# A change to a kernel

A Trainium2 kernel in raw Bass. Each change is traced through the code before it is run; then its result is given, and at the end why.

## The inputs

From the reference program:

~~~python
D_MODEL = 1024
BATCH = 1
SEQ = 2048
DEPTH = 2
DEC_BATCH = 8
DEC_SEQ = 4
PAST_LEN = 1024
PAGE_SIZE = 128
N_A_LAYERS = DEPTH // 2
N_B_LAYERS = DEPTH - N_A_LAYERS
D_A = 2 * D_MODEL
POOL_WINDOWS = (2, 4, 8, 16)
N_POOL_GROUPS = len(POOL_WINDOWS)
G_A = D_A // N_POOL_GROUPS
POOL_BUF = max(POOL_WINDOWS) - 1
N_HEADS = 8
HEAD_DIM = D_MODEL // N_HEADS // 2
KD = 2 * HEAD_DIM
VD = 2 * HEAD_DIM
D_B = N_HEADS * VD
Q_BLOCK = 128
SCALE = HEAD_DIM ** -0.5
EPS = 1e-6
kernel_name = 'yoco_pool_diffattn_decode_step'
_drawn_inputs = setup_inputs
def setup_inputs(seed: int = 0) -> dict:
    key = jax.random.key(seed)
    ks = jax.random.split(key, 32)
    n_pages = PAST_LEN // PAGE_SIZE
    n_used = DEC_BATCH * n_pages
    n_pool = (n_used * 5) // 4
    nrm = jax.random.normal
    f32 = jnp.float32
    page_table = jax.random.permutation(ks[0], n_pool)[:n_used].astype(jnp.int32).reshape(DEC_BATCH, n_pages)
    return {
        'x_prompt': nrm(ks[1], (BATCH, SEQ, D_MODEL), f32),
        'x_sample': nrm(ks[2], (DEC_BATCH, DEC_SEQ, D_MODEL), f32),
        'cache_k': nrm(ks[3], (n_pool, PAGE_SIZE, N_HEADS, KD), f32),
        'cache_v': nrm(ks[4], (n_pool, PAGE_SIZE, N_HEADS, VD), f32),
        'state_pool': nrm(ks[5], (N_A_LAYERS, DEC_BATCH, POOL_BUF, D_A), f32),
        'page_table': page_table,
        'norm_a_g': 1.0 + 0.02 * nrm(ks[6], (N_A_LAYERS, D_MODEL), f32),
        'w_in_a': nrm(ks[7], (N_A_LAYERS, D_MODEL, 2 * D_A), f32) * D_MODEL ** -0.5,
        'w_map_a': nrm(ks[8], (N_A_LAYERS, N_POOL_GROUPS, G_A, G_A), f32) * G_A ** -0.5,
        'scale_a': 1.0 + 0.02 * nrm(ks[9], (N_A_LAYERS, D_A), f32),
        'w_out_a': nrm(ks[10], (N_A_LAYERS, D_A, D_MODEL), f32) * D_A ** -0.5,
        'norm_kv_g': 1.0 + 0.02 * nrm(ks[11], (D_MODEL,), f32),
        'w_kv': nrm(ks[12], (D_MODEL, N_HEADS * (KD + VD)), f32) * D_MODEL ** -0.5,
        'norm_b_g': 1.0 + 0.02 * nrm(ks[13], (N_B_LAYERS, D_MODEL), f32),
        'w_in_b': nrm(ks[14], (N_B_LAYERS, D_MODEL, 2 * D_B), f32) * D_MODEL ** -0.5,
        'lambda_q1': 0.1 * nrm(ks[15], (N_B_LAYERS, HEAD_DIM), f32),
        'lambda_k1': 0.1 * nrm(ks[16], (N_B_LAYERS, HEAD_DIM), f32),
        'lambda_q2': 0.1 * nrm(ks[17], (N_B_LAYERS, HEAD_DIM), f32),
        'lambda_k2': 0.1 * nrm(ks[18], (N_B_LAYERS, HEAD_DIM), f32),
        'subln_g': 1.0 + 0.02 * nrm(ks[19], (N_B_LAYERS, VD), f32),
        'w_out_b': nrm(ks[20], (N_B_LAYERS, D_B, D_MODEL), f32) * D_B ** -0.5,
        'norm_f_g': 1.0 + 0.02 * nrm(ks[21], (D_MODEL,), f32),
    }
def setup_inputs(seed=0):
    import zlib
    import numpy as np
    out = dict(_drawn_inputs(seed))
    spreads = {}
    factors = {'norm_a_g': 2.753,
     'scale_a': 5.222,
     'norm_kv_g': 2.834,
     'norm_b_g': 5.712,
     'lambda_q1': 2.794,
     'lambda_k1': 3.835,
     'lambda_q2': 2.983,
     'lambda_k2': 6.024,
     'subln_g': 8.0,
     'norm_f_g': 2.721}
    for name, (base, spread) in spreads.items():
        noise = np.random.default_rng([zlib.crc32(name.encode()), seed]).standard_normal(out[name].shape)
        drawn = base * np.exp(spread * noise) if base else spread * noise
        out[name] = __import__('jax').numpy.asarray(drawn.astype(out[name].dtype))
    for name, factor in factors.items():
        out[name] = (out[name] * factor).astype(out[name].dtype)
    return out
~~~

## The kernel

This version passes the check below. Parts that the changes do not touch are left out, as marked.

~~~python
import math
from contextlib import ExitStack
import numpy as np
import concourse.bass as bass
from concourse import mybir
ALU = mybir.AluOpType
ACT = mybir.ActivationFunctionType
F32 = mybir.dt.float32
F32R = mybir.dt.float32r
I32 = mybir.dt.int32
AX_X = mybir.AxisListType.X
ds = bass.ds
P = 128
EPS = 1e-6
class Chain:
    def __init__(self, engine, sem, base, steps=None):
        self.engine, self.sem, self.base, self.n, self.steps = engine, sem, base, 0, steps
    def done(self, instruction):
# ... lines 19 to 27 left out
class Memory:
    def __init__(self, nc, ctx, part):
        self.nc, self.ctx, self.part, self.sems, self.held = nc, ctx, part, [], ExitStack()
    def sb(self, name, shape, dt=F32):
        return self.ctx.enter_context(self.nc.sbuf_tensor(f"{self.part}_{name}", shape, dt))
    def ps(self, name, shape, dt=F32):
        return self.ctx.enter_context(self.nc.psum_tensor(f"{self.part}_{name}", shape, dt))
    def sem(self, name):
        s = self.held.enter_context(self.nc.semaphore(f"{self.part}_{name}"))
        self.sems.append(s)
        return s
    def block(self):
        return self.ctx.enter_context(self.nc.Block())
    def clear(self, engine, part=slice(None)):
        for s in self.sems[part]:
            engine.sem_clear(s)
    def clear_all(self):
        with self.nc.Block() as block:
            @block.gpsimd
            def _(pool):
                self.clear(pool, slice(0, None, 5))
            @block.scalar
            def _(act):
                self.clear(act, slice(1, None, 5))
            @block.vector
            def _(dve):
                self.clear(dve, slice(2, None, 5))
            @block.tensor
            def _(pe):
                self.clear(pe, slice(3, None, 5))
            @block.sync
            def _(sp):
                self.clear(sp, slice(4, None, 5))
# ... lines 61 to 69 left out
class Norm:
    def __init__(self, m, blocks, ident, place, slots, junk, small, banks, gain, width, first_in=None, joined=None, ready=False):
        self.ready = ready
        self.joined, self.joined_in = joined, m.sem("norm_joined_in") if joined else None
        self.blocks, self.ident, self.place, self.slots, self.junk = blocks, ident, place, slots, junk
        self.banks, self.gain, self.width = banks, gain, width
# ... lines 76 to 82 stand in the diff
    def slot(self, b):
        return self.slots[b % len(self.slots)]
    def load(self, sp, b):
        src, n = self.blocks[b]
        ring = len(self.slots)
        if b >= ring:
            sp.wait_ge(self.turned, 2 * (b - ring + 1))
        if b == 0 and self.joined:
            row, more = self.joined
            sp.dma_start(self.slot(b)[row:n, :], more).then_inc(self.joined_in, 16)
            n = row
        sp.dma_start(self.slot(b)[0:n, :], src).then_inc(self.x_in[b % ring], 16)
        if b == 0 and self.gain:
            sp.dma_start(self.gain[0], self.gain[1].partition_broadcast(P)).then_inc(self.gain_in, 16)
    def square(self, act, b):
        if b == 0 and self.ready:
            act.sem_inc(self.summed, 1)
            return
        n = self.blocks[b][1]
        ring = len(self.slots)
        act.wait_ge(self.x_in[b % ring], 16 * (b // ring) + 16)
# ... lines 104 to 110 left out
    def root(self, act, b):
        if b == 0 and self.ready:
            act.sem_inc(self.rooted, 1)
# ... lines 114 to 120 left out
    def clear(self, dve):
        dve.memset(self.ss[:, :], 0.0).then_inc(self.cleared, 1)
    def average(self, dve, b):
        if b == 0 and self.ready:
            dve.sem_inc(self.averaged, 1)
# ... lines 126 to 131 left out
    def apply(self, dve, b):
        if b == 0 and self.ready:
            dve.sem_inc(self.inverted, 1)
            dve.sem_inc(self.scaled, 1)
# ... lines 136 to 172 left out
    def low(self, dve, b):
# ... lines 174 to 185 left out
class PoolLayer:
    def __init__(self, nc, ctx, D, K, even, parts, blocks, block_at):
        self.nc, self.ctx, self.D, self.K, self.parts = nc, ctx, D, K, parts
        m = self.m = Memory(nc, ctx, "pool")
        self.KC = KC = D["w_in_a"].shape[1] // P
        NG = D["w_map_a"].shape[1]
# ... lines 192 to 206 left out
        HD = D["lambda_q1"].shape[1]
# ... lines 208 to 213 left out
        R, S = parts[-1][2], D["x_prompt"].shape[1]
        self.blocks = [(blocks[-1][0], 2 * R), *blocks]
        self.block_at = [(-1, 0), *block_at]
        self.turn_banks = []
        self.norm = Norm(m, self.blocks, K["ident"], self.place, banks=self.turn_banks, slots=rows,
                         junk=m.sb("junk", [P, KC * P]), small=m.sb("stats", [P, -(-4 * len(self.blocks) // P) * P]),
                         gain=(gain[:, :], D["norm_a_g"][0]), width=KC * P, joined=(R, D["x_prompt"][0, S - R:S, :]))
    def place(self, b):
# ... lines 222 to 225 left out
    def load_w(self, sp, kind, q):
        g = q % self.NG
        src = self.columns(self.D["w_mix"], g * self.GA) if kind == "u" else self.columns(
            self.D["w_in_a"][0], self.DA + g * self.GA)
        sp.dma_start(self.wst[kind][:, :, :], src).then_inc(self.w_in_sem[kind], 16)
    def raw(self, g):
        return self.wst["uz"[g % 2]]
    def load_raw(self, sp, g, ks=slice(None)):
        first = g == 0 and ks.start == 0
        src = self.columns(self.D["w_in_a"][0], g * self.GA)
        sp.dma_start(self.raw(g)[:, ks, :], src[:, ks, :]).then_inc(self.raw_in[self.NG if first else g], 16)
    def load_map(self, sp, g):
        src = self.D["w_map_a"][0][g:g + 1].rearrange("o (k p) n -> p (o k) n", p=P)
        sp.dma_start(self.wmap[g % 2][:, :, :], src).then_inc(self.map_in[g % 2], 16)
    def run(self, nxt):
        nc, D, K, parts = self.nc, self.D, self.K, self.parts
        m, norm = self.m, self.norm
        KC, DA, NG, GA, GC = self.KC, self.DA, self.NG, self.GA, self.GC
        PN = len(parts)
        R = parts[-1][2]
# ... lines 246 to 254 left out
        NBLK = len(self.blocks)
# ... lines 256 to 412 left out
        def _(pool):
            ident, win = K["ident"], K["win"]
            pool.memset(ident[:, :], 0.0).then_inc(ident_made, 1)
# ... lines 416 to 429 left out
        def _(act):
# ... lines 431 to 480 left out
            def take(n):
# ... lines 482 to 485 left out
                if kind == "z":
                    if k >= 2:
                        act.wait_ge(taken_dve, k - 1)
                    N, NCH, CW = chunks(kind, p)
# ... lines 490 to 498 left out
                before = K["zeros"] if p == 0 else K["carry"][(p - 1) % 2]
# ... lines 500 to 541 left out
        def _(dve):
# ... lines 543 to 611 left out
            def gate(n):
                p, g, q, i, kind, j = at(n)
                k = q * GC + j
                N = parts[p][1]
# ... lines 616 to 642 left out
            def norm_step(b, step):
# ... lines 644 to 649 left out
                elif step == 2 and b == 0:
                    for i in range(2):
                        dve.wait_ge(norm.hi, i + 1)
                        dve.sem_inc(norm.lo, 1)
# ... lines 654 to 682 left out
        def _(pe):
# ... lines 684 to 704 left out
            def rows_step(g, k):
# ... lines 706 to 724 left out
                if k == 4:
# ... lines 726 to 728 left out
                    pe.transpose(ut_bank, urow[:, 0:P], K["ident"][:, :]).then_inc(u_turned, 1)
# ... lines 730 to 738 left out
                if k == 7:
                    pe.wait_ge(m_copied, g + 1)
                    pe.transpose(ut_bank, mrow[:, :], K["ident"][:, :]).then_inc(m_turned, 1)
# ... lines 742 to 752 left out
            for n in range(NT):
# ... lines 754 to 763 left out
                _, NCH, CW = chunks(kind, p)
# ... lines 765 to 774 left out
class OutLayer:
    def __init__(self, nc, ctx, D, full, rest, rows_x, early):
        self.nc, self.ctx, self.D, self.full, self.rest, self.rows_x = nc, ctx, D, full, rest, rows_x
        w = D["w_out_a"][0]
        self.KC, self.N = w.shape[0] // P, w.shape[1]
# ... lines 780 to 784 left out
        self.gst = [early[:, g0 + i * n:g0 + (i + 1) * n].rearrange("p (k n) -> p k n", k=self.KC) for i in range(2)]
# ... lines 786 to 797 left out
    def run(self, nxt, before):
        nc, D, m = self.nc, self.D, self.m
        full, rest, rows_x, KC, N, LK = self.full, self.rest, self.rows_x, self.KC, self.N, self.LK
        wst, gst, w_sem, g_sem, load_g = self.wst, self.gst, self.w_sem, self.g_sem, self.load_g
# ... lines 802 to 807 stand in the diff
        acc = [m.ps(f"acc{i}", [P, N]) for i in range(2)]
        gs = m.sb("g_sample", [P, KC, rest])
        xr = m.sb("x_sample", [P, QN])
        sample_acc = m.ps("sample_acc", [P, QN])
        x_sem, out_sem = ([m.sem(f"{n}{i}") for i in range(2)] for n in ("x_in", "out"))
        row, row_stats, junk = nxt.slots[0], m.sb("row_stats", [P, 4]), self.gst[0][:, :, :].rearrange("p k n -> p (k n)")
# ... lines 814 to 825 left out
        def _(sp):
# ... lines 827 to 854 left out
            nxt.load_w(sp, 0)
            step(0, 1, True, True)
            sp.wait_ge(sample_added, 1)
            for j in range(CG):
                sp.dma_start(D["x1"][full * P:full * P + rest, j * QN:(j + 1) * QN], xr[j * rest:(j + 1) * rest, :]
# ... lines 860 to 862 left out
                step(i, 1, True, True)
            step(pairs - 2, 0, False, True)
# ... lines 865 to 874 stand in the diff
                act.wait_ge(g_sem[s], 16 * i + 16)
                if not (isinstance(i, int) and i == 0):
# ... lines 877 to 890 left out
            act.wait_ge(nxt.row_sem, 16)
            act.wait_ge(g_lo, full)
            act.activation(junk[:, 0:N], row[:, :], ACT.Square, accum_out=row_stats[:, 0:1]).then_inc(row_squared, 1)
# ... lines 894 to 896 left out
        def _(dve):
# ... lines 898 to 927 left out
            dve.tensor_scalar(row_stats[:, 1:2], row_stats[:, 0:1], 1.0 / N, EPS, ALU.mult, ALU.add).then_inc(row_mean, 1)
# ... lines 929 to 973 left out
class Project:
    def __init__(self, nc, ctx, D, K, early, slot, parts, blocks, block_at, gains):
        self.nc, self.ctx, self.D, self.K, self.parts, self.blocks, self.block_at = nc, ctx, D, K, parts, blocks, block_at
        self.gains = gains
        m = self.m = Memory(nc, ctx, "proj")
        self.KC = D["w_kv"].shape[0] // P
# ... lines 980 to 983 left out
        n = self.KC * self.CN
# ... lines 985 to 991 stand in the diff
        src = kd[1].rearrange("(k p) n -> p k n", p=P)[:, :, c0:c0 + self.CN]
        sp.dma_start(self.wst[w % 2][:, :, :], src).then_inc(self.w_sem[w % 2], 16)
    def place(self, b):
        p, col = self.block_at[b]
        return (*self.x[p % 2], col) if col < self.CN else (*self.rest, 0)
    def run(self, even, nxt, before):
        nc, D, K, m, parts, blocks, KC, CN = self.nc, self.D, self.K, self.m, self.parts, self.blocks, self.KC, self.CN
        units, gains, wst, w_sem = self.units, self.gains, self.wst, self.w_sem
        CT = CN // P
        PN, NUN = len(parts), len(units)
        R = parts[-1][2]
# ... lines 1003 to 1008 left out
        NBLK = len(blocks)
        odd = [m.sb(f"odd_x_{n}", [P, KC, CN], F32R) for n in ("hi", "lo")]
        self.x += [even, odd]
# ... lines 1012 to 1017 stand in the diff
        acc = [m.ps(f"acc{i}", [P, CN]) for i in range(NS)]
        self.turn_banks += [m.ps(f"turn{i}", [P, KC // 2, P]) for i in range(2)]
        key_bank = m.ps("turn_keys", [P, CT, P])
# ... lines 1021 to 1028 stand in the diff
            m.sem(n) for n in ("hi", "lo", "mm", "taken_act", "taken_dve", "k_turned", "t_hi", "t_lo", "x_sample_made"))
        block = m.block()
        first_block = [min(b for b, (q, _) in enumerate(self.block_at) if q == p) for p in range(PN)] + [NBLK]
# ... lines 1032 to 1045 left out
        for n in range(len(steps)):
# ... lines 1047 to 1049 left out
            plan.append((stores[s], last_k[s]))
# ... lines 1051 to 1061 left out
        def wait_taken(eng, n):
            if kind(n) == "z":
                eng.wait_ge(taken_act, by_act[n + 1])
            else:
# ... lines 1066 to 1076 stand in the diff
        def norm_block(p, u):
            if p + 1 == PN or not 1 <= u <= first_block[p + 2] - first_block[p + 1]:
# ... lines 1079 to 1081 left out
        def _(sp):
            def store_turned(n):
# ... lines 1084 to 1087 left out
                for part, t in (("hi", th), ("lo", tl)):
                    dst = D[f"{name}T_{part}"]
# ... lines 1090 to 1095 left out
            def store_rows(n):
# ... lines 1097 to 1107 left out
                if name in "kv":
                    dst = D[name + "_prompt"][r0:r0 + rn, cols]
# ... lines 1110 to 1118 stand in the diff
                if b == 0 and w + 2 < NWU:
                    sp.wait_ge(lo, (w + 1) * KC)
# ... lines 1121 to 1123 left out
                if b == 0:
                    c = norm_block(p, u + 1)
                    if c is not None:
                        norm.load(sp, c)
                if p == PN - 1 and u == NUN // 2 + 1 and b == 0:
                    done = max(d for x, d in t_index.items() if steps[x][0] < p or steps[x][1] < NUN // 2)
                    for s in range(NR):
                        sp.wait_ge(t_out[s], 32 * len(range(s, done + 1, NR)))
                    sp.wait_ge(mm, step_at[PN - 1, 0, order[PN - 1][0]])
                    sp.wait_ge(norm.turned, 2 * NBLK)
                    nxt.first_loads(sp)
                if transposed(n):
                    store_turned(n)
                else:
                    store_rows(n)
# ... lines 1139 to 1148 stand in the diff
            stored, last = plan[n]
            if stored:
# ... lines 1151 to 1158 left out
        def _(act):
# ... lines 1160 to 1182 left out
            split(0, range(KC // 2, KC))
            norm.high(act, 1)
# ... lines 1185 to 1190 stand in the diff
                    split(w + 1, PIECES[b])
                if kind(n) == "z":
# ... lines 1193 to 1207 left out
        def _(dve):
# ... lines 1209 to 1219 left out
            def turned_low(n):
# ... lines 1221 to 1225 left out
                if transposed(n):
                    dve.wait_ge(t_lo, d + 1)
                    dve.sem_inc(taken_dve, 1)
            norm.clear(dve)
            norm.scale(dve, 0)
            norm.scale(dve, 1)
            norm.low(dve, 0)
            split(0, range(0, KC // 2))
            norm.scale(dve, 2)
            split(0, range(KC // 2, KC))
            norm.low(dve, 1)
# ... lines 1237 to 1242 stand in the diff
                    split(w + 1, PIECES[b])
                if transposed(n):
                    turned_low(n)
                elif kind(n) != "z":
# ... lines 1247 to 1255 left out
                if c is not None and b == 3:
                    norm.low(dve, c)
                    if c == NBLK - 1:
# ... lines 1259 to 1317 left out
QUAD = 4
class FirstHead:
# ... lines 1320 to 1326 stand in the diff
        self.kk = tile[:, 0:2 * S].rearrange("p (c s) -> p c s", c=2)
        self.qx = tile[:, 2 * S:4 * S].rearrange("p (c s) -> p c s", c=2)
        self.sem = self.m.sem("in")
    def first_loads(self, sp):
        HD = self.HD
        for name, dst, top, bottom in (("kT", self.kk, "hi", "lo"), ("qT", self.qx, "lo", "hi")):
            for part, rows in ((top, slice(0, HD)), (bottom, slice(HD, P))):
# ... lines 1334 to 1340 stand in the diff
        pool.iota(self.dist, [[1, S]], base=P - S, channel_multiplier=-1).then_inc(made, 1)
        pool.wait_ge(made, 1)
# ... lines 1343 to 1346 left out
class FirstPages:
    def __init__(self, nc, ctx, D, S, R, H, kp, vp):
        self.D, self.S, self.R, self.H = D, S, R, H
        NB, self.NPG = D["page_table"].shape
        m = self.m = Memory(nc, ctx, "pages")
        self.kp, self.vp = (t[:, :].rearrange("p (g n) -> p g n", g=self.NPG) for t in (kp, vp))
        self.table = m.sb("table", [1, NB * self.NPG], I32)
        self.qrow, self.krow = m.sb("q_rows", [R, H * P]), m.sb("k_rows", [R, H * P])
        self.tab_in, self.row_in = m.sem("tab_in"), m.sem("row_in")
        self.k_in, self.v_in = ([m.sem(f"{n}_in{i}") for i in range(self.NPG)] for n in "kv")
        self.V_FIRST = self.NPG // 2
    def first_rows(self, sp):
        sp.dma_start(self.table[:, :], self.D["page_table"].rearrange("(o b) g -> o (b g)", o=1)).then_inc(self.tab_in, 16)
        sp.dma_start(self.qrow[:, :], self.D["q_rows"][self.S:self.S + self.R, :]).then_inc(self.row_in, 16)
        sp.dma_start(self.krow[:, :], self.D["k_sample"]).then_inc(self.row_in, 16)
    def load(self, sp, name, b, g):
        cache, dst, sem = {"k": (self.D["cache_k"], self.kp, self.k_in), "v": (self.D["cache_v"], self.vp, self.v_in)}[name]
        n = sp.value_load(self.table[0:1, ds(b * self.NPG + g, 1)], min_val=0, max_val=cache.shape[0] - 1)
        sp.dma_start(dst[:, g, :], cache[ds(n, 1), :, :, :].rearrange("o p h d -> (o p) (h d)")).then_inc(sem[g], 16)
def attention(nc, D, K, S, H, head0, early, slot, nxt, before):
    NB = S // P
    HD = K["HD"]
# ... lines 1369 to 1373 left out
    NX, NG = 6, 5
    NSC, NAT = 3, 4
# ... lines 1376 to 1388 left out
    def group(u, g):
        j, far = blocks_of(u)
        near = -(-(j + 1) // QUAD)
        r, g = (0, g) if g < near else (1, g - near)
# ... lines 1393 to 1398 left out
    with ExitStack() as ctx:
        m = Memory(nc, ctx, "attn")
        m.sems.append(head0.sem)
        kk = [head0.kk, m.sb("k_hi_lo", [P, 2, S], F32R)]
        qx = [head0.qx, m.sb("q_lo_hi", [P, 2, S], F32R)]
        qs = [m.sb(f"q_hi_lo{i}", [P, 2, S], F32R) for i in range(2)]
        v = [early[:, 2 * i * S:(2 * i + 1) * S].rearrange("p (b n) -> p b n", n=VD) for i in range(2)]
        bias = [early[:, (2 * i + 1) * S:(2 * i + 2) * S] for i in range(2)]
        sc = [m.sb(f"scores{i}", [P, 2, (NB + 1) * P]) for i in range(NSC)]
        at = [slot[:, i * QUAD * P:(i + 1) * QUAD * P].rearrange("p (b n) -> p b n", n=P) for i in range(2)]
        at += [m.sb(f"aT{i}", [P, QUAD, P]) for i in range(2, NAT)]
        ost = [m.sb(f"o_st{i}", [P, 2, VD]) for i in range(2)]
        low = [m.sb(f"lowest{i}", [P, NX]) for i in range(NSC)]
        sums = [m.sb(f"sums{i}", [P, 4]) for i in range(NSC)]
        inv = [m.sb(f"inv{i}", [P, 4]) for i in range(NSC)]
        coef = [m.sb(f"coef{i}", [P, 2]) for i in range(NSC)]
# ... lines 1415 to 1420 stand in the diff
        (scored, reduced, expd, combined, turned, taken, applied, o_done, seq, bias_ok, passed, pool_passed) = (
            m.sem(n) for n in ("scored", "reduced", "expd", "combined", "turned", "taken", "applied", "o_done", "seq",
# ... lines 1423 to 1425 left out
        def _(sp):
            KINDS = (("kT", kk, "hi", "lo"), ("qT", qx, "lo", "hi"), ("qT", qs, "hi", "lo"))
            def load_kq(h, n, cols, sem):
                name, dst, top, bottom = KINDS[n // 2]
                part, rows = ((top, slice(0, HD)), (bottom, slice(HD, P)))[n % 2]
                src = D[f"{name}_{part}"][h * P:(h + 1) * P, cols].rearrange("(c p) s -> p c s", c=2)
                sp.dma_start(f32(dst[h % 2][rows, :, cols]), src).then_inc(sem, 16)
            def load_v(h):
                src = D["v_prompt"][:, h * P:(h + 1) * P].rearrange("(b p) n -> p b n", p=P)
                sp.dma_start(v[h % 2][:, :, :], src).then_inc(v_sem[h % 2], 16)
            def store(u):
                h = u // NP
                for r in range(2):
                    qb = blocks_of(u)[r]
                    sp.wait_ge(o_done, 2 * u + r + 1)
                    sp.dma_start(D["o_rows"][qb * P:(qb + 1) * P, h * P:(h + 1) * P], ost[u % 2][:, r, :]
# ... lines 1442 to 1447 stand in the diff
            load_v(1)
            nxt.first_rows(sp)
            for u in range(NU):
                store(u)
                h, n = divmod(u + 1, NP)
                if 1 <= h < H - 1:
                    if n == 0:
                        sp.wait_ge(scored, h * NP * NX)
                    if n < 6:
                        load_kq(h + 1, n, slice(0, S), kq_in[(h + 1) % 2])
                    elif n == 6:
                        sp.wait_ge(applied, h * NP * NG)
                        load_v(h + 1)
                elif h == H - 1:
                    if n == 0:
                        sp.wait_ge(nxt.tab_in, 16)
                        sp.wait_ge(scored, h * NP * NX)
                    if n < nxt.NPG // 2:
                        nxt.load(sp, "k", 0, 2 * n)
                        nxt.load(sp, "k", 0, 2 * n + 1)
                    elif n == nxt.NPG // 2:
                        sp.wait_ge(applied, h * NP * NG)
                        sp.wait_ge(reduced, h * NP * NX)
                        sp.wait_ge(bias_ok, H)
                        for g in range(nxt.V_FIRST):
                            nxt.load(sp, "v", 0, g)
            for s in out_sem:
                sp.wait_ge(s, 16 * NU)
# ... lines 1476 to 1482 stand in the diff
                    pool.wait_ge(reduced, h * NP * NX)
                pool.sem_inc(pool_passed, 1)
                pool.tensor_scalar(bias[(h + 1) % 2][:, :], bias[h % 2][:, :], 2.0 ** (-8.0 / H), None, ALU.mult
                                   ).then_inc(bias_ok, 1)
        @block.tensor
        def _(pe):
            def score(u, x):
# ... lines 1490 to 1494 left out
                qb = blocks_of(u)[r]
# ... lines 1496 to 1502 stand in the diff
                if idx >= 2:
# ... lines 1504 to 1510 stand in the diff
                    pe.matmul(out[:, o:o + w], qx[a][:, c, q], keys, start=True, stop=False)
                    last = pe.matmul(out[:, o:o + w], q_again, keys, start=False, stop=True)
                last.then_inc(scored, 1)
            def turn(u, g):
# ... lines 1515 to 1522 left out
                for kb in kbs:
                    last = pe.transpose(t_ps[idx % 2][:, kb % QUAD, :], sc[u % NSC][:, 0, a0 + kb * P:a0 + (kb + 1) * P],
                                        K["ident"][:, :])
# ... lines 1526 to 1558 left out
        def _(act):
            def exp(u, i):
                if not 0 <= u < NU:
                    return
                s, r, c = u % NSC, i // 2, i % 2
                x = i + 2 * r
                act.wait_ge(reduced, u * NX + x + 1)
                part = sc[s][:, c, span(u, r)]
                act.activation(part, part, ACT.Exp, scale=-1.0, bias=low[s][:, x:x + 1],
                               accum_out=sums[s][:, i:i + 1]).then_inc(expd, 1)
            def take(u, g):
                if not 0 <= u < NU:
# ... lines 1571 to 1576 stand in the diff
                act.activation(at[idx % NAT][:, 0:n, :], t_ps[idx % 2][:, 0:n, :], ACT.Copy).then_inc(taken, 1)
            def result(u, r):
# ... lines 1579 to 1583 left out
                act.activation(ost[u % 2][:, r, :], o_ps[r], ACT.Copy, scale=inv[u % NSC][:, 2 * r:2 * r + 1]).then_inc(o_done, 1)
# ... lines 1585 to 1597 left out
        def _(dve):
            def reduce(u, x):
                if u >= NU:
                    return
                s, h = u % NSC, u // NP
                r, c, k0, n = chunk(u, x)
                qb = blocks_of(u)[r]
                idx = u * NX + x
                if x == 0 and u >= NSC:
# ... lines 1607 to 1612 stand in the diff
                a0 = span(u, r).start + k0
                dve.wait_ge(scored, idx + 1)
                dve.sem_inc(passed, 1)
                dve.tensor_tensor_reduce(sc[s][:, c, a0:a0 + n], s_ps[idx % 2][:, 0:n], bias[h % 2][:, b0:b0 + n], -SCALE,
                                         low[s][:, x - 2:x - 1] if x >= 4 else -BIG, ALU.add, ALU.min,
                                         low[s][:, x:x + 1]).then_inc(reduced, 1)
            def combine(u, r):
                if not 0 <= u < NU:
                    return
                s = u % NSC
                dve.wait_ge(expd, 4 * u + 2 * r + 2)
                if u >= NSC:
                    dve.wait_ge(o_done, 2 * (u - NSC) + r + 1)
                pair = slice(2 * r, 2 * r + 2)
                dve.reciprocal(inv[s][:, pair], sums[s][:, pair]).then_inc(seq, 1)
# ... lines 1628 to 1632 left out
                part = span(u, r)
                dve.scalar_tensor_tensor(out=sc[s][:, 0, part], in0=sc[s][:, 1, part], scalar=coef[s][:, r:r + 1],
                                         in1=sc[s][:, 0, part], op0=ALU.mult, op1=ALU.add).then_inc(combined, 1)
# ... lines 1636 to 1645 left out
def sample_attention(nc, D, K, S, H, NB, TS, first_pages, last, before):
    HD = K["HD"]
    R = NB * TS
# ... lines 1649 to 1651 left out
    ROWS = P
# ... lines 1653 to 1655 left out
    NPG, PG = D["page_table"].shape[1], D["cache_k"].shape[1]
# ... lines 1657 to 1661 left out
    NG = NPG // GP
    HH = H // 2
    with ExitStack() as ctx:
        m = Memory(nc, ctx, "smp")
        qrow, krow, kp, vp = first_pages.qrow, first_pages.krow, first_pages.kp, first_pages.vp
        row_in, k_in, v_in = first_pages.row_in, first_pages.k_in, first_pages.v_in
# ... lines 1668 to 1675 left out
        low = m.sb("lowest", [ROWS, NG + 1])
        ssum, rsum, coef, lamc, tcol, scol, ccol = (
# ... lines 1678 to 1703 left out
        def _(sp):
# ... lines 1705 to 1720 left out
            def sample_stored():
                sp.wait_ge(o_out, 16 * H * NB)
# ... lines 1723 to 1731 left out
        def _(pool):
# ... lines 1733 to 1750 left out
            def store(b):
# ... lines 1752 to 1756 left out
                pool.wait_ge(o_out, 16 * H * (b + 1))
                pool.sem_inc(o_stored, 1)
# ... lines 1759 to 1761 left out
            pool.sem_inc(o_stored, FREE)
# ... lines 1763 to 1771 left out
        def _(dve):
            CONSTS = 6 + PAIR + 2
            c = Chain(dve, seq, 0, CONSTS)
            ident = K["ident"]
            dve.sem_inc(taken[1], FREE)
            dve.sem_inc(reduced, FREE)
# ... lines 1778 to 1798 left out
            def diagonal(b, first):
# ... lines 1800 to 1804 left out
                for comp in range(2):
                    part = slice(comp * HD, (comp + 1) * HD)
                    for i in range(PAIR):
                        at = i * SLOT + comp * TS
                        dve.tensor_copy(qd[part, i * CG:(i + 1) * CG, at:at + TS],
                                        qT[part, i * CG:(i + 1) * CG, ds(b * TS, TS)]).then_inc(q_ready, 1)
                dve.tensor_copy(know[:, :, :], kn[:, :, ds(b * TS, TS)]).then_inc(q_ready, 1)
            def pages(b, gs):
# ... lines 1813 to 1820 left out
            def reduce(b, place):
                ps = n_ps if place == NG else s_ps[place][:, :]
                cols = slice(PAST, KEYS) if place == NG else slice(place * GP * P, (place + 1) * GP * P)
                if place:
                    dve.wait_ge(reduced, FREE + b * (NG + 1) + place)
                dve.wait_ge(scored, b * (NG + 1) + place + 1)
                dve.sem_inc(passed, 1)
                dve.tensor_tensor_reduce(pr[:, cols], ps, bias[:, cols], -SCALE, low[:, place - 1:place] if place else -BIG,
                                         ALU.add, ALU.min, low[:, place:place + 1]).then_inc(reduced, 1)
            def weigh(b):
# ... lines 1831 to 1834 left out
                dve.tensor_tensor(coef[:, :], rsum[:, :], lamc[:, :], ALU.mult).then_inc(seq, 1)
                dve.wait_ge(seq, k + 2)
                dve.tensor_scalar(mc[:, :], sel[:, :], coef[:, 0:1], None, ALU.mult).then_inc(mixed, 1)
# ... lines 1838 to 1882 left out
        def _(act):
            act.sem_inc(taken[0], FREE)
            def pages(b, first, gs=range(NPG)):
# ... lines 1886 to 1932 left out
        def _(pe):
            ident = K["ident"]
            pe.sem_inc(o_taken, FREE)
            pe.wait_ge(row_in, 32)
            for j in range(4):
                src = qrow if j < 2 else krow
# ... lines 1939 to 2026 left out
class LastLayer:
    def __init__(self, nc, ctx, D, K, full, rest, H, w_hi, squares):
        self.D, self.K, self.full, self.rest, self.H = D, K, full, rest, H
        w = D["w_out_b"][0]
        self.KC, self.N = KC, N = w.shape[0] // P, w.shape[1]
# ... lines 2032 to 2042 left out
        self.o, self.z, self.x1 = ([m.sb(f"{n}{i}", [P, N]) for i in range(2)] for n in ("o", "z", "x1"))
# ... lines 2044 to 2057 left out
    def load_oz(self, sp, b, s, n=P):
        for src, t in ((self.D["o_rows"], self.o), (self.D["z_rows"], self.z)):
            sp.dma_start(t[s][0:n, :], src[ds(b * P, n), :]).then_inc(self.oz_sem[s], 16)
    def load_x1(self, sp, b, s, n=P):
        sp.dma_start(self.x1[s][0:n, :], self.D["x1"][ds(b * P, n), :]).then_inc(self.x_sem[s], 16)
# ... lines 2063 to 2083 left out
    def sync(self, sp, sample_stored):
# ... lines 2085 to 2088 left out
        def store(b, s, n=P):
            sp.wait_ge(self.done, b + 1)
# ... lines 2091 to 2141 left out
    def post_act(self, act, b, s, n=P):
        act.wait_ge(self.added, b + 1)
        act.activation(self.sq[s][0:n, :], self.x1[s][0:n, :], ACT.Square, accum_out=self.ys[s][0:n, :]).then_inc(self.y_sq, 1)
# ... lines 2145 to 2169 left out
    def post_dve(self, dve, b, s, n=P):
        x1 = self.x1[s]
        dve.wait_ge(self.mm, b + 1)
        dve.wait_ge(self.x_sem[s], 8 * (b - s) + 16)
        dve.tensor_tensor(x1[0:n, :], self.acc[s][0:n, :], x1[0:n, :], ALU.add).then_inc(self.added, 1)
        dve.wait_ge(self.y_sq, b + 1)
        dve.tensor_scalar(self.ys[s][0:n, :], self.ys[s][0:n, :], 1.0 / self.N, EPS, ALU.mult, ALU.add).then_inc(self.y_mean, 1)
# ... lines 2177 to 2184 left out
        dve.scalar_tensor_tensor(out=self.y[s][0:n, :], in0=x1[0:n, :], scalar=self.yq[s][0:n, 0:1], in1=self.gf[0:n, :],
                                 op0=ALU.mult, op1=ALU.mult).then_inc(self.done, 1)
# ... lines 2187 to 2205 left out
def program(nc, D):
    S, DM = D["x_prompt"].shape[1:]
    NB, TS = D["x_sample"].shape[:2]
    R = NB * TS
# ... lines 2210 to 2212 left out
    KC = DM // P
    D["gatedT"] = nc.dram_tensor("gatedT", (DA, NT), F32, kind="Internal").ap()
    D["w_mix"] = nc.dram_tensor("w_mix", (DM, DA), F32, kind="Internal").ap()
    for n in ("x1", "q_rows", "z_rows", "o_rows"):
        D[n] = nc.dram_tensor(n, (NT, DM), F32, kind="Internal").ap()
    for n in ("kT_hi", "kT_lo", "qT_hi", "qT_lo"):
        D[n] = nc.dram_tensor(n, (DM, S), F32, kind="Internal").ap()
# ... lines 2220 to 2225 left out
    with ExitStack() as ctx:
        m = Memory(nc, ctx, "all")
        K = {"ident": m.sb("ident", [P, P]), "neglam": m.sb("neg_lambda", [P, 1]), "gain_v": m.sb("gain_v", [P, 1]),
             "gain_kv": m.sb("gain_kv", [P, KC]), "gain_b": m.sb("gain_b", [P, KC])}
        PARTS = 4
        part = S // PARTS
        parts = [(p * part, part + (R if p == PARTS - 1 else 0), R if p == PARTS - 1 else 0) for p in range(PARTS)]
        blocks = [(D["x_prompt"][0, b * P:(b + 1) * P, :], P) for b in range(S // P)] + [(x_sample, R)]
# ... lines 2234 to 2236 left out
        H = D["cache_k"].shape[2]
        K["HD"] = D["lambda_q1"].shape[1]
        size = 2 * KC * part
        halves = lambda t: [t[:, i * KC * part:(i + 1) * KC * part].rearrange("p (k t) -> p k t", k=KC) for i in range(2)]
        with ExitStack() as below:
            even = Memory(nc, below, "even").sb("x", [P, size], F32R)
        with ExitStack() as back:
            r = Memory(nc, back, "region")
            early = r.sb("early", [P, size])
            with ExitStack() as front:
# ... lines 2247 to 2253 left out
                layer = PoolLayer(nc, front, D, K, halves(even), parts, blocks, block_at)
                layer.run(out)
            with ExitStack() as below:
                queries = Memory(nc, below, "first").sb("queries", [P, KC * P], F32R)
            slot = r.sb("slot", [P, KC * P])
            with ExitStack() as below:
                kq0 = Memory(nc, below, "first").sb("kq", [P, 4 * S], F32R)
            with ExitStack() as below:
                w_hi = Memory(nc, below, "last").sb("w_hi", [P, KC, D["w_out_b"].shape[2]], F32R)
            with ExitStack() as middle:
                proj = Project(nc, middle, D, K, early, slot, parts, x1_blocks, block_at, gains)
                head0 = FirstHead(nc, back, D, K, S, kq0, queries, early)
                with ExitStack() as inner:
                    out.ctx, out.m.ctx = inner, inner
# ... lines 2268 to 2278 stand in the diff
                    end = sample_attention(nc, D, K, S, H, NB, TS, pages, final, done)
                    end.clear_all()
                    for used in (done, end, head0.m, pages.m, final.m):
# ... lines 2282 to 2285 left out
def kernel(**inputs):
    import concourse.bacc as bacc
    from concourse.bass_utils import run_bass_kernel_spmd as run
    nc = bacc.Bacc("TRN2", target_bir_lowering=False, num_devices=1)
    arrays, D = {}, {}
# ... lines 2291 to 2293 left out
        D[name] = nc.dram_tensor(f"in_{name}", a.shape, mybir.dt.from_np(a.dtype), kind="ExternalInput").ap()
    (B, S, DM), (DB, TS, _) = inputs["x_prompt"].shape, inputs["x_sample"].shape
    _, page, H, KD = inputs["cache_k"].shape
# ... lines 2297 to 2305 left out
        D[name] = nc.dram_tensor(f"out_{name}", shape, F32, kind="ExternalOutput").ap()
# ... lines 2307 to 2309 left out
~~~

## The check

Each version is built for the chip and then run in the instruction-level simulator with its race detector on. The run must end, and the outputs must be finite and agree with the reference within bounds. A version can fail by a data race, a semaphore race, a deadlock, NaN or inf, wrong values, a read of memory that it has not written, or a refusal by the build. The simulator fills memory that was never written with NaN and refuses most reads of bytes that still belong to an earlier tile.

## Change 1, to the kernel above

~~~diff
--- before.py
+++ after.py
@@ -76,7 +76,7 @@
         NB, ring = len(blocks), len(slots)
         self.half = width // P // 2
         self.ss, self.mean, self.rt, self.rstd = (small[:, i * NB:(i + 1) * NB] for i in range(4))
-        self.x_in = [first_in if i == 0 and first_in else m.sem(f"norm_x_in{i}") for i in range(ring)]
+        self.x_in = [first_in[i] if first_in and i < len(first_in) else m.sem(f"norm_x_in{i}") for i in range(ring)]
         (self.gain_in, self.cleared, self.summed, self.averaged, self.rooted, self.inverted, self.scaled, self.turned,
          self.hi, self.lo) = (m.sem("norm_" + n) for n in (
              "gain_in", "cleared", "summed", "averaged", "rooted", "inverted", "scaled", "turned", "hi", "lo"))
@@ -802,6 +802,8 @@
         CG = 4
         QN = N // CG
         wh, wl = m.sb("w_hi", [P, KC, N], F32R), m.sb("w_lo", [P, KC, N], F32R)
+        with ExitStack() as below:
+            next_row = Memory(nc, below, "proj").sb("next_row", [P, N])
         gh = [m.sb(f"g_hi{i}", [P, KC, P], F32R) for i in range(2)]
         gl = [m.sb(f"g_lo{i}", [P, KC, P], F32R) for i in range(2)]
         xs = [m.sb(f"x{i}", [P, N]) for i in range(2)]
@@ -865,10 +867,13 @@
             step(pairs - 2, 1, False, True)
             sp.dma_start(nxt.slots[0][:, :], D["x1"][0:P, :]).then_inc(nxt.row_sem, 16)
             step(pairs - 1, 0, False, False)
+            sp.dma_start(next_row[:, :], D["x1"][P:2 * P, :]).then_inc(nxt.next_sem, 16)
             step(pairs - 1, 1, False, False)
+        def finish(sp):
             for s in range(2):
                 sp.wait_ge(out_sem[s], 16 * pairs)
             sp.wait_ge(sample_out, 16 * CG)
+        self.finish = finish
         @block.scalar
         def _(act):
             def split(i, s, first=0):
@@ -985,7 +990,7 @@
         self.wst = [early[:, i * n:(i + 1) * n].rearrange("p (k n) -> p k n", k=self.KC) for i in range(2)]
         self.w_sem = [m.sem(f"w_in{i}") for i in range(2)]
         self.slots, self.x, self.turn_banks = [slot], [], []
-        self.row_sem = m.sem("row_in")
+        self.row_sem, self.next_sem = m.sem("row_in"), m.sem("next_row_in")
     def load_w(self, sp, w):
         i, kd = self.units[w % len(self.units)]
         c0 = kd[2] * self.W + i * self.CN
@@ -1012,6 +1017,7 @@
         wh = [m.sb(f"w_hi{i}", [P, KC, CN], F32R) for i in range(2)]
         wl = [m.sb(f"w_lo{i}", [P, KC, CN], F32R) for i in range(2)]
         self.slots += [m.sb(f"x{i}", [P, KC * P]) for i in range(2)]
+        junk = m.sb("junk", [P, KC * P])
         res = [m.sb(f"res{i}", [P, CN]) for i in range(NS)]
         th = [m.sb(f"turned_hi{i}", [P, CN], F32R) for i in range(NR)]
         tl = [m.sb(f"turned_lo{i}", [P, CN], F32R) for i in range(NR)]
@@ -1021,8 +1027,8 @@
         xs = m.sb("x_sample", [P, len(gains), KC, R])
         self.rest = [m.sb(f"rest_x_{n}", [P, KC, R], F32R) for n in ("hi", "lo")]
         assert R * CT == P
-        norm = Norm(m, blocks, K["ident"], self.place, self.slots, m.sb("junk", [P, KC * P]),
-                    m.sb("stats", [P, 4 * NBLK]), self.turn_banks, None, KC * P, self.row_sem, ready=True)
+        m.sb("room", [P, KC * P // 2])
+        norm = Norm(m, blocks, K["ident"], self.place, self.slots, junk, m.sb("stats", [P, 4 * NBLK]), self.turn_banks, None, KC * P, [self.row_sem, self.next_sem], ready=True)
         out_sem = [m.sem(f"out{i}") for i in range(NS)]
         t_out = [m.sem(f"turned_out{i}") for i in range(NR)]
         hi, lo, mm, taken_act, taken_dve, k_turned, t_hi, t_lo, xs_made = (
@@ -1066,11 +1072,12 @@
                 eng.wait_ge(taken_dve, by_dve[n + 1])
         def tokens(p, b):
             return parts[p][0] + b * P, (P if b < CT else R)
-        bias_made = m.sem("bias_made")
+        bias_made, rows_stored = m.sem("bias_made"), m.sem("rows_stored")
         assert NWU % 2 == 0
         @block.gpsimd
         def _(pool):
-            before.clear(pool)
+            pool.wait_ge(rows_stored, 1)
+            before.m.clear(pool)
             pool.wait_ge(lo, (NWU - 1) * KC)
             pool.wait_ge(mm, step_at[PN - 1, NUN - 2, CT] + 1)
             nxt.first_bias(pool, bias_made)
@@ -1110,9 +1117,10 @@
                 else:
                     dst = D[name + "_rows"][r0:r0 + rn, cols]
                 sp.dma_start(dst, res[n % NS][:, :]).then_inc(out_sem[n % NS], 16)
-            norm.load(sp, 1)
             norm.load(sp, 2)
             self.load_w(sp, 1)
+            before.finish(sp)
+            sp.sem_inc(rows_stored, 1)
             norm.load(sp, 3)
             for n, (p, u, b) in enumerate(steps):
                 w = p * NUN + u
@@ -1139,10 +1147,12 @@
                 late = late_keys(n)
                 if late is not None:
                     store_turned(late)
+        def finish(sp):
             for s in range(NS):
                 sp.wait_ge(out_sem[s], 16 * stores[s])
             for s in range(NR):
                 sp.wait_ge(t_out[s], 32 * len(range(s, len(t_index), NR)))
+        self.finish = finish
         def take(eng, n):
             p, u, b = steps[n]
             eng.wait_ge(mm, n + 1)
@@ -1185,6 +1195,7 @@
             norm.moments(act, 3)
             norm.high(act, 2)
             norm.high(act, 3)
+            act.wait_ge(rows_stored, 1)
             for n, (p, u, b) in enumerate(steps):
                 w = p * NUN + u
                 if b < CT:
@@ -1237,6 +1248,7 @@
             norm.scale(dve, 3)
             norm.low(dve, 2)
             norm.low(dve, 3)
+            dve.wait_ge(rows_stored, 1)
             for n, (p, u, b) in enumerate(steps):
                 w = p * NUN + u
                 if b < CT:
@@ -1320,7 +1332,7 @@
     def __init__(self, nc, ctx, D, K, S, tile, queries, early):
         self.D, self.S, self.HD, self.H = D, S, K["HD"], D["cache_k"].shape[2]
         self.near = S // P // 2 - 1
-        self.first_q = queries[:, 0:4 * P].rearrange("p (c s) -> p c s", c=2)
+        self.first_q = queries[:, 0:8 * P].rearrange("p (c s) -> p c s", c=2)
         self.dist, self.bias = early[:, 0:S].bitcast(I32), early[:, S:2 * S]
         self.SCALE = float(self.HD) ** -0.5
         self.m = Memory(nc, ctx, "head0")
@@ -1334,7 +1346,7 @@
                 src = self.D[f"{name}_{part}"][0:P, :].rearrange("(c p) s -> p c s", c=2)
                 sp.dma_start(f32(dst[rows, :, :]), src).then_inc(self.sem, 16)
         for part, rows in (("hi", slice(0, HD)), ("lo", slice(HD, P))):
-            src = self.D[f"qT_{part}"][0:P, self.near * P:(self.near + 2) * P].rearrange("(c p) s -> p c s", c=2)
+            src = self.D[f"qT_{part}"][0:P, (self.near - 1) * P:(self.near + 3) * P].rearrange("(c p) s -> p c s", c=2)
             sp.dma_start(f32(self.first_q[rows, :, :]), src).then_inc(self.sem, 16)
     def first_bias(self, pool, made):
         S, slope = self.S, 2.0 ** (-8.0 / self.H)
@@ -1415,6 +1427,7 @@
         s_ps = [m.ps(f"s{i}", [P, CH]) for i in range(2)]
         t_ps = [m.ps(f"t{i}", [P, QUAD, P]) for i in range(2)]
         o_ps = [m.ps(f"o{i}", [P, QUAD * P])[:, 0:VD] for i in range(2)]
+        heads_stored = m.sem("heads_stored")
         kq_in = [m.sem(f"kq_in{i}") for i in range(2)]
         v_sem = [m.sem(f"v_in{i}") for i in range(2)]
         out_sem = [m.sem(f"o_out{i}") for i in range(2)]
@@ -1442,6 +1455,8 @@
                                  ).then_inc(out_sem[u % 2], 16)
             for n in (4, 5):
                 load_kq(0, n, slice(0, S), kq_in[0])
+            before.finish(sp)
+            sp.sem_inc(heads_stored, 1)
             load_v(0)
             for n in range(6):
                 load_kq(1, n, slice(0, S), kq_in[1])
@@ -1476,7 +1491,8 @@
         @block.gpsimd
         def _(pool):
             pool.sem_inc(bias_ok, 1)
-            before.clear(pool)
+            pool.wait_ge(heads_stored, 1)
+            before.m.clear(pool)
             for h in range(H - 1):
                 pool.wait_ge(bias_ok, h + 1)
                 if h:
@@ -1496,7 +1512,7 @@
                 idx = u * NX + x
                 if u == 0 and x == 0:
                     pe.wait_ge(head0.sem, 96)
-                elif u == 1 and x == 0:
+                elif u == 2 and x == 0:
                     pe.wait_ge(kq_in[0], FIRST_KQ)
                 elif u % NP == 0 and x == 0:
                     pe.wait_ge(kq_in[a], 96 * (h // 2) + (96 if a else FIRST_KQ))
@@ -1504,7 +1520,7 @@
                     pe.wait_ge(reduced, idx - 1)
                 out = s_ps[idx % 2]
                 q = slice(qb * P, (qb + 1) * P)
-                q_again = qs[a][:, c, q] if u else head0.first_q[:, c, (qb - head0.near) * P:(qb - head0.near + 1) * P]
+                q_again = qs[a][:, c, q] if u >= 2 else head0.first_q[:, c, (qb - head0.near + 1) * P:(qb - head0.near + 2) * P]
                 for o in range(0, n, 512):
                     w = min(512, n - o)
                     keys = kk[a][:, c, k0 + o:k0 + o + w]
@@ -1571,6 +1587,8 @@
                     return
                 n = len(group(u, g)[1])
                 idx = u * NG + g
+                if u == 0 and g == 0:
+                    act.wait_ge(heads_stored, 1)
                 act.wait_ge(turned, idx + 1)
                 if idx >= NAT:
                     act.wait_ge(applied, idx + 1 - NAT)
@@ -1607,6 +1625,8 @@
                     dve.wait_ge(turned, (u - NSC + 1) * NG)
                 if x == 0 and u % NP == 0:
                     dve.wait_ge(bias_ok, h + 1)
+                if u == 1 and x == 0:
+                    dve.wait_ge(heads_stored, 1)
                 if x >= 4:
                     dve.wait_ge(reduced, idx - 1)
                 b0 = S - (qb + 1) * P + k0
@@ -2268,11 +2288,11 @@
                     out.run(proj, layer.m)
                 layer.m.held.close()
                 even2 = Memory(nc, middle, "even2").sb("x", [P, size], F32R)
-                proj.run(halves(even2), head0, out.m)
+                proj.run(halves(even2), head0, out)
                 out.m.held.close()
             with ExitStack() as hold:
                 pages = FirstPages(nc, hold, D, S, R, H, Memory(nc, hold, "hold").sb("kq", [P, 4 * S]), early)
-                done = attention(nc, D, K, S, H, head0, early, slot, pages, proj.m)
+                done = attention(nc, D, K, S, H, head0, early, slot, pages, proj)
                 proj.m.held.close()
                 with ExitStack() as above:
                     final = LastLayer(nc, above, D, K, S // P, R, H, w_hi, slot)
~~~

### Trace

1. The diff, hunk by hunk.
 - Norm: `first_in` becomes a list, so `x_in[0]` and `x_in[1]` can both be handed over.
 - OutLayer: `next_row` [P,1024] is taken after `wh, wl` and released at once. A load of `x1[P:2P]` into it raises `nxt.next_sem`. The final waits move into `finish`.
 - Project: adds `next_sem`. `junk` moves up to follow the slots, and `room` [P,512] goes in before `stats`. Adds `rows_stored`. `norm.load(sp, 1)` goes away, `before.finish` comes in, pool, act and dve wait on `rows_stored`, and its own final waits become `finish`.
 - FirstHead: `first_q` goes from 4P to 8P columns, query blocks 6..9.
 - attention: adds `heads_stored`. SP finishes Project's stores after loads 4 and 5. Pool waits before clearing. Act waits at take(0,0), dve at reduce(1,0). PE waits for `kq_in[0]` at u == 2, and `first_q` serves u = 0 and 1.
 - program: passes the layer objects instead of their memories.

2. Does `next_row` coincide with Project's `x0`? Let B be the byte after `slot`.
 - OutLayer has KC = 16, N = 1024, so wh and wl take 64 KiB each and `next_row` is B+128K..132K.
 - Project has even2 at 32K, odd 2×16K, wh 2×16K and wl 2×16K, which is 128K; then x0 is B+128K..132K. They match, provided lines 980-983 and 1003-1008 allocate nothing.

3. `next_row` also lies on `gh[0]` (B+128K..136K). Is that still read when the load is issued? The load follows `step(pairs - 1, 0, False, False)`, the step of the last even block (the body of `step` is left out). Its finished result appears to need that block's matmuls, and the remaining block uses `gh[1]`. The DRAM row is block 1, stored in the first trip, with its ring reused many times since. No fault is visible.

4. Semaphore of norm block 1: `x_in[1]` is now `next_sem`, one DMA of 16, and square(1) waits 16*(1//3)+16 = 16. Block 4 reuses slot 1 and waits for 32. With the old load removed, no double increment arises. Load 2 uses its own semaphore and DRAM rows stored long before. Load 3 comes after `finish`.

5. Clears: SP meets every `out_sem` and `sample_out` in `before.finish(sp)`, then does `sem_inc(rows_stored, 1)`; pool waits for that before `before.m.clear(pool)`. The `heads_stored` pattern is the same, and `proj.m.held.close()` follows attention. No wait on an old semaphore is left after its clear. For deadlock: SP's finish waits only on already issued DMAs, and load 3 needs `turned` from block 0, which comes before act's and dve's new waits. No cycle.

6. OutLayer stores still in flight read xs0 at B+160K..164K, xs1 at 164K..168K, and xr at 170K..171K (gs is 168K..170K). Project writes before `rows_stored`: wst[1] (in `early`, below B), even2, wh, wl (all below 128K), slots (128K..136K), junk (136K..140K), stats. Everything but stats is clear by address.
 - Stats: after junk come res (NS × 2K), th and tl (NR × 2K each), xs 2K (two gains), rest 2K, room 2K. Write T = NS + 2·NR; stats begins at B + 146K + 2T·1K.
 - NS and NR are in left-out lines. PSUM has 8 banks, and two turn banks and one key bank leave NS ≤ 5.
 - With NS = 5, NR = 3, T = 11 and stats begins at exactly 168K, on gs and past xs1. Without `room` it would be 166K, inside xs1. T = 8, 9 or 10 would leave it at 162K..166K, inside xs0 or xs1; T = 12 puts it on xr. T = 11 is the value for which this padding makes sense, and it is safe here.

7. The same question for attention. Project stores in flight at its end read the last contents of res, th and tl. For T = 11, tl ends at B+162K = 165888 bytes, and the last tl buffer begins at 163840.
 - Attention's layout in bytes from B: kq 32768; table 256 gives 33024; q_rows and k_rows give 41216; kk1, qx1, qs0, qs1 at 16384 each give 106752; three `scores` of 17408 give 158976; aT2 and aT3 give 163072; two `o_st` give 165120; then `lowest`, `sums`, `inv`, `coef`, under 400 bytes.
 - sc0 is 106752..124160 and sc1 ends at 141568, below res at 143360. sc2 overlaps res and th, and dve touches it only after the wait at u == 1. aT2, aT3 and `o_st` come after act's wait at take(0,0) (`result` being later).

8. The small buffers: `lowest0` starts at 165120, inside the last tl buffer 163840..165888. Does reduce(0,0) wait? Its waits are `dve.wait_ge(scored, idx + 1)` and `dve.wait_ge(bias_ok, h + 1)`, and pool raises `bias_ok` first before its own wait for `heads_stored`. The added wait is only `if u == 1 and x == 0`. PE's score(0,0) waits on `head0.sem` 96, whose loads SP issued in Project at `u == NUN // 2 + 1`, before the second half's turned stores. So nothing orders the DMA that reads tl's last buffer before dve's write of `low[s][:, x:x + 1]`. exp(0,·) writes `sums` with no such wait either.

9. Does anything in Project already wait for that store? SP's `t_out` waits inside the loop cover indices up to `done`, which for the last part stops at units below NUN//2. Ring reuse waits cover all but the last NR stores. The final `t_out` waits are in `finish`, run by SP in attention beside dve's first reduce. The Trainium skill, under "DMA: Bandwidth & Descriptors", says that only the full completion semaphore shows a DMA has ended; the block boundary supplies no such wait in these lines. The old code closed this with the waits that were moved away.

10. `first_q`: 8P = 1024 columns fill `queries` exactly (KC*P = 1024). Blocks 6..9: u = 0 uses near and near+1, and u = 1 the outer two if `blocks_of` spreads outward (left out). The offset `qb - near + 1` then runs 0..3. The data comes from qT, whose whole head 0 is already loaded into `qx` beside it, after the same t_out waits. It shares bytes with at[0] and at[1]; take(0,·) must follow score(1,·) on PE. The PE loop is left out, but three score buffers and the guards for negative u suggest turn(0) comes after score(1). It stays open but likely sound.

11. Space: Project ends near B+168.3K, with early, slot and constants about 36.6K below, so about 205K of 208K. It fits.

12. Weighing: the handover of the row, the clears and the space hold. The exposed place is the write of `lowest0` and `sums0` in attention over the last tl buffer, whose store has not been waited for. It rests on T = 11, inferred from `room`; T ≤ 10 would free it but would put stats on xs0 or xs1 for T = 7..10. Either way an unordered access is likely. In real time the store may well have finished, so values would probably be right, and the race detector would be the one to report it. The forecast is a data race.

Verdict before the run: it fails with a data race (chance of passing: 42 in 100).

### Result

The version read memory that it had not written, or went out of bounds.

~~~text
RuntimeError: Attempt to read data for sbuf tensor proj_x0 (id: 78) accessed memory that's potentially conflicting with
  - proj_next_row (line 32, 
~~~

## Trying a fix

The message refuses a read through `proj_x0` of bytes that conflict with `proj_next_row`. Its line 32 is in `Memory.sb`, the helper that creates both tensors; the rest is cut. The added `sp.dma_start(next_row[:, :], D["x1"][P:2 * P, :])` fills the row through `next_row`. `norm.load(sp, 1)` is gone, so block 1 is read through `self.slots[1]`, which is `x0`. Both start 128 KiB above the base in the trace's sum, but equal addresses do not make them one tensor. A repair must write and read through one handle, as `nxt.slots[0]`, `kq0` and `queries` do. Appending `next_row` to the slots keeps the early load; `x0` then only reserves bytes. Steps 8 and 9 found a separate, likely fault that the refusal could hide: `lowest0` and `sums0` precede `heads_stored`. That wait moves to u == 0.

~~~diff
--- before.py
+++ after.py
@@ -805,4 +805,5 @@
         with ExitStack() as below:
             next_row = Memory(nc, below, "proj").sb("next_row", [P, N])
+        nxt.slots.append(next_row)
         gh = [m.sb(f"g_hi{i}", [P, KC, P], F32R) for i in range(2)]
         gl = [m.sb(f"g_lo{i}", [P, KC, P], F32R) for i in range(2)]
@@ -1017,5 +1018,6 @@
         wh = [m.sb(f"w_hi{i}", [P, KC, CN], F32R) for i in range(2)]
         wl = [m.sb(f"w_lo{i}", [P, KC, CN], F32R) for i in range(2)]
-        self.slots += [m.sb(f"x{i}", [P, KC * P]) for i in range(2)]
+        m.sb("x0", [P, KC * P])
+        self.slots.append(m.sb("x1", [P, KC * P]))
         junk = m.sb("junk", [P, KC * P])
         res = [m.sb(f"res{i}", [P, CN]) for i in range(NS)]
@@ -1626,5 +1628,5 @@
                 if x == 0 and u % NP == 0:
                     dve.wait_ge(bias_ok, h + 1)
-                if u == 1 and x == 0:
+                if u == 0 and x == 0:
                     dve.wait_ge(heads_stored, 1)
                 if x >= 4:
~~~

Slot 1 is now the tensor that the early load fills, and blocks 4, 7 and later also use it, so no read goes through `x0`. The ring stays at three and no address moves. The earlier `heads_stored` wait orders `lowest0` and, through `reduced`, `sums0` after the stores; SP waits there only for DMAs already issued, so no cycle arises. Left-out lines around `gh[0]`, `first_q` and the stats could still hide a race, but passing is more likely. Chance of passing: 75 in 100.

The patched version passed the check.

The pass confirms that one handle for writing and reading block 1 satisfies the check; this was not run on a chip. The bytes and transfers stay the same there, so that part only quiets the check. The third edit adds order for a race that rests on left-out lines and was never tested alone. It gives up the overlap of unit 0's reduces with the stores of Project; a signal after the last `t_out` waits alone would be narrower.

## Why change 1 failed

The check states the deciding rule: it refuses most reads of bytes that still belong to an earlier tile. Equal addresses do not pass them on to a later one. Before the change, `norm.load(sp, 1)` wrote block 1 through the same handle that Norm reads. If lines 980-983 and 1003-1008 allocate nothing, as step 2 assumed, the same 4096 bytes per partition would hold the row on a chip, guarded by `next_sem` at 16. This fault is then the checker's objection only.

The trace in hindsight. Step 2 compared addresses and closed with "They match". Step 4 then added "With the old load removed, no double increment arises", checking the semaphore count but not the owner of the bytes. Step 12 repeated the error when it counted "the handover of the row" among the things that hold. The printed code showed two separate `sb` calls with a release between them, and no write under `x0` before block 1 is read; the first load through it is that of block 4. The verdict of failure was right, but the data race that step 12 forecast is not what the run reported.

Step 8 found a second exposure, `lowest0` and `sums0` over the last `tl` buffer. Its sums recount correctly but rest on an inferred T = 11. No run shows the race: the refusal comes earlier, in Project, and the patched version already has the earlier wait. Step 12 says T = 7..10 where step 6 listed 8..10; T = 7 puts stats at 160K, on `xs0`, so 7 belongs in the list.

To carry over. When a load is moved ahead into a tile that is released and then allocated again under another name, check that the reader uses the handle that was written. Equal addresses and a correct semaphore count do not satisfy this checker.
